# Layer-0 differential attention: gate multiplication moved into the per-head output step, with the projection order and the y-chunk loads rearranged

A Trainium2 kernel in Tile, reviewed for correctness before it was run.

## The reference

~~~python
import math
import jax, jax.numpy as jnp
from jax import lax
import numpy as np
D_MODEL = 1024
BATCH = 1
SEQ = 256
DEPTH = 2
DEC_BATCH = 1
DEC_SEQ = 1024
PAST_LEN = 256
GRID_W = 64
N_MIXERS = 2
MIX_WIDTH = D_MODEL
DA_HEADS = 8
DA_DH = 64
DA_DV = 2 * DA_DH
DA_IN = 2 * DA_HEADS * 2 * DA_DH + DA_HEADS * DA_DV + MIX_WIDTH
MLA_HEADS = 8
MLA_Q_LORA = 384
MLA_KV_LORA = 256
MLA_NOPE = 128
MLA_ROPE = 64
MLA_DV = 128
MLA_IN = MLA_Q_LORA + MLA_KV_LORA + MLA_ROPE + MIX_WIDTH
ROPE_THETA = 10000.0
NORM_EPS = 1e-6
Q_BLOCK = 128
kernel_name = 'diffmla_prefix_diffusion_step'
F32 = jnp.float32
def rmsnorm(x, g):
    xf = x.astype(F32)
    y = xf * lax.rsqrt(jnp.mean(xf * xf, axis=-1, keepdims=True) + NORM_EPS)
    return (y * g.astype(F32)).astype(x.dtype)
def axial_rope(n_tokens, dim):
    rows = n_tokens // GRID_W
    row = jnp.repeat(jnp.arange(rows), GRID_W).astype(F32)
    col = jnp.tile(jnp.arange(GRID_W), rows).astype(F32)
    n_freq = dim // 4
    inv = ROPE_THETA ** (-jnp.arange(n_freq, dtype=F32) / n_freq)
    ang = jnp.concatenate([row[:, None] * inv, col[:, None] * inv], axis=-1)
    return jnp.cos(ang), jnp.sin(ang)
def apply_rope(x, cos, sin):
    shape = (cos.shape[0],) + (1,) * (x.ndim - 3) + (cos.shape[-1],)
    cos = cos.reshape(shape)
    sin = sin.reshape(shape)
    xf = x.astype(F32)
    half = x.shape[-1] // 2
    x1, x2 = xf[..., :half], xf[..., half:]
    out = jnp.concatenate([x1 * cos - x2 * sin, x1 * sin + x2 * cos], axis=-1)
    return out.astype(x.dtype)
def ada_mod(cond, w, b):
    m = jax.nn.silu(cond) @ w + b
    if m.ndim == 2:
        m = m[:, None, :]
    shift, scale, gate = jnp.split(m, 3, axis=-1)
    return shift, scale, gate
def map_query_blocks(fn, q):
    b, s = q.shape[0], q.shape[1]
    if s % Q_BLOCK != 0 or s <= Q_BLOCK:
        return fn(q)
    nb = s // Q_BLOCK
    qb = jnp.swapaxes(q.reshape((b, nb, Q_BLOCK) + q.shape[2:]), 0, 1)
    out = jnp.swapaxes(lax.map(fn, qb), 0, 1)
    return out.reshape((b, s) + out.shape[3:])
def diff_project(h, w_in):
    b, s = h.shape[:2]
    proj = h @ w_in
    nq = DA_HEADS * 2 * DA_DH
    q, k, v, gate = jnp.split(proj, [nq, 2 * nq, 2 * nq + DA_HEADS * DA_DV], axis=-1)
    q = q.reshape(b, s, DA_HEADS, 2, DA_DH)
    k = k.reshape(b, s, DA_HEADS, 2, DA_DH)
    v = v.reshape(b, s, DA_HEADS, DA_DV)
    return q, k, v, gate
def diff_attend(q, k, v, gate, lam, lam_init, g_sub):
    scale = DA_DH ** -0.5
    def block(qb):
        s = jnp.einsum('bqhcd,bkhcd->bhcqk', qb, k, preferred_element_type=F32) * scale
        p = jax.nn.softmax(s, axis=-1)
        w = p[:, :, 0] - lam * p[:, :, 1]
        return jnp.einsum('bhqk,bkhe->bqhe', w.astype(v.dtype), v)
    o = map_query_blocks(block, q)
    o = rmsnorm(o, g_sub) * (1.0 - lam_init)
    b, sq = o.shape[:2]
    return o.reshape(b, sq, MIX_WIDTH) * jax.nn.silu(gate)
def mla_project(h, w_in, g_qa, w_qb, g_kva):
    b, s = h.shape[:2]
    proj = h @ w_in
    q_a, kv_a, k_pe, gate = jnp.split(
        proj, [MLA_Q_LORA, MLA_Q_LORA + MLA_KV_LORA, MLA_Q_LORA + MLA_KV_LORA + MLA_ROPE], axis=-1)
    q = (rmsnorm(q_a, g_qa) @ w_qb).reshape(b, s, MLA_HEADS, MLA_NOPE + MLA_ROPE)
    c_kv = rmsnorm(kv_a, g_kva)
    return q, c_kv, k_pe, gate
def mla_rope(q, k_pe, cos, sin):
    q_pe = apply_rope(q[..., MLA_NOPE:], cos, sin)
    q = jnp.concatenate([q[..., :MLA_NOPE], q_pe], axis=-1)
    return q, apply_rope(k_pe, cos, sin)
def mla_attend(q, c_kv, k_pe, gate, w_kvb):
    b, sk = c_kv.shape[:2]
    kv = (c_kv @ w_kvb).reshape(b, sk, MLA_HEADS, MLA_NOPE + MLA_DV)
    k_nope, v = kv[..., :MLA_NOPE], kv[..., MLA_NOPE:]
    k = jnp.concatenate(
        [k_nope, jnp.broadcast_to(k_pe[:, :, None, :], (b, sk, MLA_HEADS, MLA_ROPE))], axis=-1)
    scale = (MLA_NOPE + MLA_ROPE) ** -0.5
    def block(qb):
        s = jnp.einsum('bqhd,bkhd->bhqk', qb, k, preferred_element_type=F32) * scale
        p = jax.nn.softmax(s, axis=-1)
        return jnp.einsum('bhqk,bkhe->bqhe', p.astype(v.dtype), v)
    o = map_query_blocks(block, q)
    sq = o.shape[1]
    return o.reshape(b, sq, MIX_WIDTH) * jax.nn.silu(gate)
def setup_inputs(seed: int = 0) -> dict:
    key = jax.random.key(seed)
    ks = iter(jax.random.split(key, 32))
    n_diff = (DEPTH + 1) // 2
    n_mla = DEPTH // 2
    def nrm(shape, scale=1.0):
        return jax.random.normal(next(ks), shape, F32) * scale
    def gain(shape):
        return 1.0 + nrm(shape, 0.05)
    return {
        'x_prompt': nrm((BATCH, SEQ, D_MODEL)),
        'x_sample': nrm((DEC_BATCH, DEC_SEQ, D_MODEL)),
        'cache_diff_k': nrm((DEC_BATCH, n_diff, PAST_LEN, DA_HEADS, 2, DA_DH)),
        'cache_diff_v': nrm((DEC_BATCH, n_diff, PAST_LEN, DA_HEADS, DA_DV)),
        'cache_mla_ckv': nrm((DEC_BATCH, n_mla, PAST_LEN, MLA_KV_LORA)),
        'cache_mla_kpe': nrm((DEC_BATCH, n_mla, PAST_LEN, MLA_ROPE)),
        'c': nrm((DEC_BATCH, D_MODEL)),
        'c_ctx': nrm((D_MODEL,)),
        'w_ada': nrm((DEPTH, D_MODEL, 3 * D_MODEL), 0.5 * D_MODEL ** -0.5),
        'b_ada': nrm((DEPTH, 3 * D_MODEL), 0.01),
        'g_pre': gain((DEPTH, D_MODEL)),
        'g_post': gain((DEPTH, D_MODEL)),
        'w_out': nrm((DEPTH, MIX_WIDTH, D_MODEL), MIX_WIDTH ** -0.5),
        'da_w_in': nrm((n_diff, D_MODEL, DA_IN), D_MODEL ** -0.5),
        'da_lam_q1': nrm((n_diff, DA_DH), 0.1),
        'da_lam_k1': nrm((n_diff, DA_DH), 0.1),
        'da_lam_q2': nrm((n_diff, DA_DH), 0.1),
        'da_lam_k2': nrm((n_diff, DA_DH), 0.1),
        'da_g_sub': gain((n_diff, DA_DV)),
        'mla_w_in': nrm((n_mla, D_MODEL, MLA_IN), D_MODEL ** -0.5),
        'mla_g_qa': gain((n_mla, MLA_Q_LORA)),
        'mla_w_qb': nrm((n_mla, MLA_Q_LORA, MLA_HEADS * (MLA_NOPE + MLA_ROPE)), MLA_Q_LORA ** -0.5),
        'mla_g_kva': gain((n_mla, MLA_KV_LORA)),
        'mla_w_kvb': nrm((n_mla, MLA_KV_LORA, MLA_HEADS * (MLA_NOPE + MLA_DV)), MLA_KV_LORA ** -0.5),
    }
def reference(x_prompt, x_sample, cache_diff_k, cache_diff_v, cache_mla_ckv, cache_mla_kpe,
              c, c_ctx, w_ada, b_ada, g_pre, g_post, w_out,
              da_w_in, da_lam_q1, da_lam_k1, da_lam_q2, da_lam_k2, da_g_sub,
              mla_w_in, mla_g_qa, mla_w_qb, mla_g_kva, mla_w_kvb):
    x_ctx = x_prompt
    x_lat = x_sample
    s_lat = x_lat.shape[1]
    rope_da = axial_rope(s_lat, DA_DH)
    rope_mla = axial_rope(s_lat, MLA_ROPE)
    st_dk, st_dv, st_ckv, st_kpe = [], [], [], []
    for i in range(DEPTH):
        j = i // N_MIXERS
        kind = i % N_MIXERS
        sh_c, sc_c, gt_c = ada_mod(c_ctx, w_ada[i], b_ada[i])
        sh_l, sc_l, gt_l = ada_mod(c, w_ada[i], b_ada[i])
        hc = rmsnorm(x_ctx, g_pre[i]) * (1.0 + sc_c) + sh_c
        hl = rmsnorm(x_lat, g_pre[i]) * (1.0 + sc_l) + sh_l
        if kind == 0:
            lam_init = 0.8 - 0.6 * math.exp(-0.3 * i)
            lam = (jnp.exp(jnp.sum(da_lam_q1[j].astype(F32) * da_lam_k1[j].astype(F32)))
                   - jnp.exp(jnp.sum(da_lam_q2[j].astype(F32) * da_lam_k2[j].astype(F32)))
                   + lam_init)
            qc, kc, vc, gc = diff_project(hc, da_w_in[j])
            st_dk.append(kc)
            st_dv.append(vc)
            oc = diff_attend(qc, kc, vc, gc, lam, lam_init, da_g_sub[j])
            ql, kl, vl, gl = diff_project(hl, da_w_in[j])
            ql = apply_rope(ql, *rope_da)
            kl = apply_rope(kl, *rope_da)
            kl = jnp.concatenate([kl, cache_diff_k[:, j]], axis=1)
            vl = jnp.concatenate([vl, cache_diff_v[:, j]], axis=1)
            ol = diff_attend(ql, kl, vl, gl, lam, lam_init, da_g_sub[j])
        else:
            qc, ckv_c, kpe_c, gc = mla_project(hc, mla_w_in[j], mla_g_qa[j], mla_w_qb[j], mla_g_kva[j])
            st_ckv.append(ckv_c)
            st_kpe.append(kpe_c)
            oc = mla_attend(qc, ckv_c, kpe_c, gc, mla_w_kvb[j])
            ql, ckv_l, kpe_l, gl = mla_project(hl, mla_w_in[j], mla_g_qa[j], mla_w_qb[j], mla_g_kva[j])
            ql, kpe_l = mla_rope(ql, kpe_l, *rope_mla)
            ckv_all = jnp.concatenate([ckv_l, cache_mla_ckv[:, j]], axis=1)
            kpe_all = jnp.concatenate([kpe_l, cache_mla_kpe[:, j]], axis=1)
            ol = mla_attend(ql, ckv_all, kpe_all, gl, mla_w_kvb[j])
        x_ctx = x_ctx + gt_c * rmsnorm(oc @ w_out[i], g_post[i])
        x_lat = x_lat + gt_l * rmsnorm(ol @ w_out[i], g_post[i])
    state_diff_k = jnp.stack(st_dk, axis=1)
    state_diff_v = jnp.stack(st_dv, axis=1)
    state_mla_ckv = jnp.stack(st_ckv, axis=1)
    state_mla_kpe = jnp.stack(st_kpe, axis=1)
    return (x_ctx, x_lat, state_diff_k, state_diff_v, state_mla_ckv, state_mla_kpe)
_drawn_inputs = setup_inputs
def setup_inputs(seed=0):
    import zlib
    import numpy as np
    out = dict(_drawn_inputs(seed))
    spreads = {}
    factors = {'cache_mla_kpe': 3.976,
     'b_ada': 2.78,
     'g_post': 2.84,
     'da_lam_q1': 200.0,
     'da_lam_k1': 2.86,
     'da_lam_q2': 2.905,
     'da_g_sub': 4.059,
     'mla_g_qa': 8.0}
    for name, (base, spread) in spreads.items():
        noise = np.random.default_rng([zlib.crc32(name.encode()), seed]).standard_normal(out[name].shape)
        drawn = base * np.exp(spread * noise) if base else spread * noise
        out[name] = __import__('jax').numpy.asarray(drawn.astype(out[name].dtype))
    for name, factor in factors.items():
        out[name] = (out[name] * factor).astype(out[name].dtype)
    return out
~~~

## The kernel before

This version passed the check below.

Parts that the change does not touch are left out, as marked.

~~~python
from contextlib import ExitStack
import concourse.bass as bass
import concourse.tile as tile
from concourse import mybir
from concourse.masks import make_identity
from concourse._compat import with_exitstack
F32 = mybir.dt.float32
F32R = mybir.dt.float32r
BF16 = mybir.dt.bfloat16
AF = mybir.ActivationFunctionType
ALU = mybir.AluOpType
AX = mybir.AxisListType
PSUM = bass.MemoryType.PSUM
DRAM = bass.MemoryType.DRAM
P = 128
D = 1024
KC = 8
H = 8
EPS = 1e-6
NPAIR = 5
CTXP = 4
class Ctx:
    pass
class Feeder:
    def __init__(self, gen):
        self.gen = gen
        self.done = 0.0
    def to(self, ns):
        while self.done < ns:
            v = next(self.gen, None)
            if v is None:
                return
            self.done += v
class Later:
    def __init__(self, every):
        self.every = every
        self.n = 0
        self.queue = []
    def add(self, gen, delay, key=None):
        self.queue.append((self.n + delay, gen, key))
    def tick(self):
        self.n += 1
        if self.n % self.every == 0 and self.queue and self.queue[0][0] <= self.n:
            self.step()
    def step(self):
        if next(self.queue[0][1], self) is self:
            self.queue.pop(0)
            return False
        return True
    def finish(self, key):
        while any(k == key for _, _, k in self.queue):
            self.step()
def drain(gen):
    for _ in gen:
        pass
def f32(ap):
    return ap.bitcast(F32)
class K:
    P1 = "k0 q0 k1 q1 k2 q2 k3 q3"
    P2 = "v1 a0 a1 v2 g0 a2 v3 a3 g1 a4 a5 g2 y3"
    YA = (6, 7)
    YS = [32 + 4 * n for n in range(6)] + [60 + 2 * n for n in range(6)] + [78 + 3 * n for n in range(5)]
    DA, DB, DC = "kqv", "kqkk", "vvv"
    QO, QE, KS, VS = (3, 3, 6, 7), (2, 4, 7, 11), (3, 5, 6, 6), (6, 7, 8, 9, 10, 10, 12)
    HD, HE, ND = 44, 3, 12
    HL = (1, 2, 3, 5, 6, 7)
    AC = 215.0
    WARM = 12
    DP, DT = 1, 3
    ORDER = (0, 1, CTXP, 2, 3)
    OUT0, OUT1 = ((0, 1, CTXP), (2, 3)), (tuple(range(NPAIR)),)
    ORD1 = OUT0[0] + OUT0[1]
    FEV, FOD, FX = (0.4, 0.4, 0.6, 1.0, 2.0, 0.4), (0.1, 0.1, 0.2, 0.3, 0.3, 0.1), (0.0, 0.0, 1.0, 1.6, 0.5, 0.6)
    def __init__(self, tc, I, O):
        self.tc = tc
        self.nc = tc.nc
        self.I = I
        self.O = O
        self.n = 0
    def t(self, pool, shape, tag, dt=F32, bufs=None):
        self.n += 1
        kw = {} if bufs is None else {"bufs": bufs}
        return pool.tile(list(shape), dt, tag=tag, name=f"{tag}_{self.n}", **kw)
    @staticmethod
    def x_pair(pr, lat, ctx):
        rows = lat[0, pr * 256:(pr + 1) * 256] if pr < CTXP else ctx[0]
        return rows.rearrange("(t p) n -> p t n", p=P)
    def constants(self, cp, tmp, ps):
        nc, I = self.nc, self.I
        rb = self.t(tmp, [96, P], "rb")
        vecs = [I["c"][0], I["c_ctx"], I["g_pre"][0], I["g_pre"][1], I["g_post"][0], I["g_post"][1]]
        for i, v in enumerate(vecs):
            nc.scalar.dma_start(rb[8 * i:8 * i + 8, :], v.rearrange("(a p) -> a p", p=P))
        nc.scalar.dma_start(rb[48:96, :], I["b_ada"].rearrange("l (a p) -> (l a) p", p=P))
        idt = self.t(tmp, [P, P], "idt")
        make_identity(nc, idt)
        self.identr = self.t(cp, [P, P], "identr", F32R)
        nc.vector.tensor_copy(self.identr, idt)
        self.ident = f32(self.identr)
        self.mhalf = self.t(cp, [P, 2], "mhalf")
        nc.gpsimd.memset(self.mhalf, -0.5)
        pt = self.t(ps, [P, 512], "pj")
        nc.tensor.transpose(pt[:, 0:96], rb, self.ident[:96, :96])
        self.cols = self.t(cp, [P, 12, 8], "cols")
        nc.vector.tensor_copy(self.cols, pt[:, 0:96].rearrange("p (a b) -> p a b", b=8))
        th = self.t(cp, [P, 2, 8], "th")
        nc.scalar.activation(th, self.cols[:, 0:2, :], AF.Tanh, scale=0.5)
        cc = self.t(cp, [P, 2, 8], "cc")
        nc.vector.tensor_scalar(out=cc, in0=self.cols[:, 0:2, :], scalar1=0.5, scalar2=0.0,
# ... lines 110 to 153 left out
    def ada_item(self, l, ch, pj, pool, mtag):
        W = self.I["w_ada"][l].rearrange("(kc p) n -> p kc n", p=P)
        def load():
            ws = [self.t(self.wp, [P, 512], ("wh", "wl")[k % 2]) for k in range(KC)]
            for k, w in enumerate(ws):
                self.nc.sync.dma_start(w, W[:, k, ch * 512:(ch + 1) * 512])
# ... lines 160 to 185 left out
    def ada_columns(self, l, ch, m, ps, pstag):
# ... lines 187 to 190 left out
        self.ada_put(l, ch // 2, 4 * (ch % 2), pc[:, 0:8].rearrange("p (k c) -> p k c", c=2))
    def ada_put(self, l, sec, k0, src):
        nc = self.nc
        n = src.shape[1]
        o = self.ada[l][:, sec, k0:k0 + n, :]
        br = lambda v: v.unsqueeze(2).to_broadcast([P, n, 2])
        nc.vector.tensor_tensor(out=o, in0=src, in1=br(self.bias1[:, 3 * l + sec, k0:k0 + n]), op=ALU.add)
        if sec > 0:
            nc.vector.tensor_tensor(out=o, in0=o, in1=br(self.cols[:, (2 if sec == 1 else 4) + l, k0:k0 + n]),
                                    op=ALU.mult)
    def rstd(self, pool, ss, n, width=1, tag="rs"):
        nc = self.nc
        v = self.t(pool, [P, width], tag + "v")
        nc.vector.tensor_scalar(out=v, in0=ss, scalar1=1.0 / n, scalar2=EPS, op0=ALU.mult, op1=ALU.add)
        r = self.t(pool, [P, width], tag)
        nc.gpsimd.tensor_tensor(out=r, in0=v, in1=self.mhalf[:, 0:width], op=ALU.pow)
        return r
    def norm_pair(self, xs, pool, sp):
        nc = self.nc
        n = len(xs[0])
        ss = self.t(sp, [P, n, 2], "ss")
        for i, pieces in enumerate(xs):
            for j, x in enumerate(pieces):
                nc.scalar.activation(self.t(pool, [P, D], "junk", BF16)[:, 0:x.shape[1]], x, AF.Square,
                                     accum_out=ss[:, j, i:i + 1])
        if n == 2:
            nc.vector.tensor_tensor(out=ss[:, 0, :], in0=ss[:, 0, :], in1=ss[:, 1, :], op=ALU.add)
        r = self.rstd(sp, ss[:, 0, :], D, 2)
        for i, pieces in enumerate(xs):
            for x in pieces:
# ... lines 221 to 227 left out
    def norm_pair_to_hT(self, xs, l, pair, big, pool, ps, pstag):
        nc = self.nc
        hh, hl = self.hT[pair] = self.big_pair(self.hG, pair)
        cond = 1 if pair == CTXP else 0
        for kk in range(0, KC, 2):
            pt = self.t(ps, [P, 2, 256], pstag)
            for j in range(2):
                for i, pieces in enumerate(xs):
                    x, o = (pieces[0], 0) if len(pieces) == 1 or kk < 6 else (pieces[1], 6)
                    nc.tensor.transpose(pt[:, j, i * P:(i + 1) * P], x[:, (kk + j - o) * P:(kk + j - o + 1) * P],
                                        self.ident)
            for j in range(2):
                k = kk + j
                a = self.ada[l][:, 1, k, cond:cond + 1]
                s = self.ada[l][:, 0, k, cond:cond + 1]
                full = self.t(pool, [P, 256], "hfull", bufs=3 - l)
                nc.scalar.activation(full, pt[:, j, :], AF.Identity, scale=a, bias=s)
                nc.vector.tensor_copy(hh[:, k, :], full)
                nc.vector.tensor_tensor(out=hl[:, k, :], in0=full, in1=f32(hh[:, k, :]), op=ALU.subtract)
            yield kk
    def weights(self, W, cols, kb=2, ks=None):
        nc, wp = self.nc, self.wp
        nk = W.shape[1]
        tot = sum(w for _, w in cols)
        out = []
        for k0 in range(*(ks or (0, nk)), kb):
            kn = min(kb, nk - k0)
            wh = self.t(wp, [P, kn, tot], "wh", F32R)
            wl = self.t(wp, [P, kn, tot], "wl", F32R)
            st = self.t(wp, [P, kn, tot], "wst", bufs=3)
            o = 0
            for off, w in cols:
                nc.sync.dma_start(st[:, :, o:o + w], W[:, k0:k0 + kn, off:off + w])
                o += w
            nc.scalar.copy(wh, st)
            nc.vector.tensor_tensor(out=wl, in0=st, in1=f32(wh), op=ALU.subtract)
            out += [(wh[:, j, :], wl[:, j, :]) for j in range(kn)]
# ... lines 265 to 283 left out
    def weights_x(self, W, cols):
        nc, wp = self.nc, self.wp
        nk = W.shape[1]
        out = []
        for k0 in range(0, nk, 2):
            kn = min(2, nk - k0)
            wh = self.t(wp, [P, 2, kn, P], "wh", F32R)
            wl = self.t(wp, [P, 2, kn, P], "wl", F32R)
            st = self.t(wp, [P, kn, 256], "wst", bufs=3)
            o = 0
            for off, w in cols:
# ... lines 295 to 297 left out
            vh, vl = (w.rearrange("p x k (g d) -> p (k g) x d", g=4) for w in (wh, wl))
            nc.scalar.copy(vh, sv)
            nc.vector.tensor_tensor(out=vl, in0=sv, in1=f32(vh), op=ALU.subtract)
            out += [(wh[:, :, j, :], wl[:, :, j, :]) for j in range(kn)]
# ... lines 302 to 305 left out
    def l0_qk_item(self, kind, hp):
        nc, I, c = self.nc, self.I, self.c
        W = I["da_w_in"][0].rearrange("(kc p) n -> p kc n", p=P)
        dst = (self.qsd if kind == "q" else self.ksd)[hp]
        def put(src, x, t0, n, copy):
            hi = self.t(c.rp, [P, 512], "hi", F32R, bufs=4)[:, 0:n]
            lo = self.t(c.rp, [P, 512], "lo", F32R, bufs=4)[:, 0:n]
            copy(hi, src)
            nc.vector.tensor_tensor(out=lo, in0=src, in1=f32(hi), op=ALU.subtract)
            for j, v in ((0, hi), (1, lo)):
                nc.sync.dma_start(dst[2 * j + x][:, t0:t0 + n], f32(v))
        def turn(raw, t0):
# ... lines 318 to 321 left out
            for x in range(2):
                put(pt[:, x].rearrange("p t k -> p (t k)"), x, t0, 256, nc.scalar.copy)
        def gen(ws):
            if kind == "k":
                cr = self.t(c.stg, [P, 2, 256], "s")
                nc.sync.dma_start(cr, I["cache_diff_k"][0, 0, :, 2 * hp:2 * hp + 2].rearrange(
                    "(t p) h c d -> p t (h c d)", p=P))
                halves = self.t(c.stg, [P, 2, 256], "s")
                for t in range(2):
                    nc.vector.tensor_copy(halves[:, t, :].rearrange("p (x g d) -> p x g d", g=4, x=2),
                                          cr[:, t, :].rearrange("p (g x d) -> p x g d", g=4, x=2))
            for tg in range(2):
                hh, hl = self.hG[tg]
                r = []
                for x in range(2):
# ... lines 337 to 344 left out
                    r.append(self.t(c.rp, [P, 512], f"r{x}", bufs=2))
                    nc.scalar.copy(r[x], ps)
                    if x == 0:
                        yield 693
# ... lines 349 to 375 left out
            if kind == "k":
                mixed, raw = (self.t(c.stg, [P, 2, 256], "s") for _ in range(2))
                nc.scalar.copy(mixed, ps)
                for t in range(2):
                    nc.vector.tensor_copy(raw[:, t, :].rearrange("p (g x d) -> p x g d", g=4, x=2),
# ... lines 381 to 385 left out
            else:
                for x in range(2):
                    put(ps[:, x, :], x, 1024, 256, nc.scalar.copy)
                yield 360
        return lambda: self.weights_x(W, [((0 if kind == "q" else 1024) + hp * 256, 256)]), gen
    def l0_tok_item(self, kind, hp, each=None):
        nc, I, c = self.nc, self.I, self.c
        W = I["da_w_in"][0].rearrange("(kc p) n -> p kc n", p=P)
        def gen(ws):
            for pr in range(NPAIR):
# ... lines 396 to 409 left out
                else:
                    g = self.t(c.stg, [P, 2, 256], "s")
                    nc.scalar.activation(g, ps, AF.Tanh, scale=0.5)
                    nc.vector.scalar_tensor_tensor(out=g, in0=g, scalar=1.0, in1=ps, op0=ALU.add, op1=ALU.mult)
                    nc.sync.dma_start(self.gdram[pr].rearrange("(t p) n -> p t n", p=P)[:, :, hp * 256:(hp + 1) * 256],
                                      g)
                if each:
# ... lines 417 to 420 left out
        return lambda: self.weights(W, [((2048 if kind == "v" else 3072) + hp * 256, 256)]), gen
    def l0_split_v(self, hp, src, slot):
        nc, c = self.nc, self.c
        hi, lo = (self.t(c.stg, [P, 2, 256], "s", F32R) for _ in range(2))
        nc.scalar.copy(hi, src)
        nc.vector.tensor_tensor(out=lo, in0=src, in1=f32(hi), op=ALU.subtract)
        for o, v in zip(self.vd[hp], (hi, lo)):
            nc.sync.dma_start(o[:, slot:slot + 2, :], f32(v))
    def l0_cached_v(self, hp):
        cr = self.t(self.c.stg, [P, 2, 256], "s")
        self.nc.sync.dma_start(cr, self.I["cache_diff_v"][0, 0, :, 2 * hp:2 * hp + 2].rearrange(
            "(t p) h d -> p t (h d)", p=P))
        self.l0_split_v(hp, cr, 8)
    def l0_put_v(self, hp, pr, ps):
        nc = self.nc
        self.l0_split_v(hp, ps, 2 * pr if pr < CTXP else 10)
        if pr == CTXP:
            raw = self.t(self.c.stg, [P, 2, 256], "s")
            nc.scalar.copy(raw, ps)
            nc.sync.dma_start(self.O["dv"][0, 0, :, 2 * hp:2 * hp + 2].rearrange("(t p) h d -> p t (h d)", p=P), raw)
    def l0_v_part(self, ps, pr, ws, k0, kn):
# ... lines 442 to 457 left out
    def l0_load_v(self, h):
        nc, c = self.nc, self.c
        o = h % 2 * P
        v = [self.t(c.vp, [P, 12, P], f"v{x}", F32R) for x in "hl"]
        for t, src in zip(v, self.vd[h // 2]):
            nc.sync.dma_start(f32(t), src[:, :, o:o + P])
        return v
    def l0_load_q(self, h, pr):
# ... lines 466 to 468 left out
        for o in range(2):
            for b in range(4):
                src = self.qsd[h // 2][b ^ 2 * o][r:r + 64, pr * 256:(pr + 1) * 256]
                nc.sync.dma_start(f32(q)[32 * b:32 * b + 32, :, o, :], src.rearrange("(c d) t -> d c t", c=2))
        return q
    def l0_scores(self, u, q, ks):
        nc, c = self.nc, self.c
        kl = ks
        if u.pr == CTXP:
            S = self.t(c.sp, [P, 4, 256], "S")
# ... lines 479 to 494 left out
            for j in range(4):
                nc.scalar.activation(e[:, j * 256:(j + 1) * 256], S[:, j, :], AF.Exp, bias=bias[:, j:j + 1],
                                     scale=0.125, accum_out=u.Z[:, j:j + 1])
            u.es = e
            yield
# ... lines 500 to 506 left out
        A = []
        for cc in range(2):
            S = self.t(c.sp, [P, 1024], "S")
# ... lines 510 to 524 left out
        for cc in range(2):
            nc.scalar.activation(u.es[cc][:, 0:1024], A[cc], AF.Exp, bias=bias[:, cc:cc + 1], scale=0.125,
                                 accum_out=u.zA[:, cc:cc + 1])
            nc.scalar.activation(u.es[cc][:, 1024:1280], mid[:, cc, :], AF.Exp, bias=bias[:, cc:cc + 1],
                                 scale=0.125, accum_out=u.Z[:, cc:cc + 1])
        yield
    def l0_weigh(self, u):
        nc, c = self.nc, self.c
        Z = u.Z
        if u.pr == CTXP:
            rz = self.t(c.st, [P, 4], "rzx", bufs=1)
            nc.vector.reciprocal(rz, Z)
            cf = self.t(c.st, [P, 2], "cfx", bufs=1)
            nc.vector.scalar_tensor_tensor(out=cf, in0=Z[:, 0:4:2], scalar=self.neglam, in1=rz[:, 1:4:2],
                                           op0=ALU.mult, op1=ALU.mult)
            for i in range(2):
                w = u.es[:, (2 * i + 1) * 256:(2 * i + 2) * 256]
                nc.vector.scalar_tensor_tensor(out=w, in0=w, scalar=cf[:, i:i + 1],
                                               in1=u.es[:, 2 * i * 256:(2 * i + 1) * 256], op0=ALU.mult, op1=ALU.add)
            u.rz = [rz[:, 0:1], rz[:, 2:3]]
            return
        nc.vector.tensor_tensor(out=Z, in0=Z, in1=u.zA, op=ALU.add)
        rz = self.t(c.st, [P, 2], "rz", bufs=6)
        nc.vector.reciprocal(rz, Z)
        cf = self.t(c.st, [P, 1], "cf")
        nc.vector.scalar_tensor_tensor(out=cf, in0=Z[:, 0:1], scalar=self.neglam, in1=rz[:, 1:2],
                                       op0=ALU.mult, op1=ALU.mult)
        e0, w = u.es
        for c0, cn in u.groups:
            sl = slice(c0 * P, (c0 + cn) * P)
            nc.vector.scalar_tensor_tensor(out=w[:, sl], in0=w[:, sl], scalar=cf, in1=e0[:, sl],
                                           op0=ALU.mult, op1=ALU.add)
        u.rz = [rz[:, 0:1]]
        u.e = w
    def l0_turn_ctx(self, u):
        nc, c = self.nc, self.c
        u.pth, u.ptl = ([self.t(c.pt, [P, 2, 256], f"pt{x}2", F32R)] for x in "hl")
        tp = self.t(c.tp, [P, 2, 256], "pj")
        for i in range(2):
            for j in range(2):
                o = (2 * i + 1) * 256 + j * P
                nc.tensor.transpose(tp[:, j, i * P:(i + 1) * P], u.es[:, o:o + P], self.ident)
        nc.scalar.copy(u.pth[0], tp)
        nc.vector.tensor_tensor(out=u.ptl[0], in0=tp, in1=f32(u.pth[0]), op=ALU.subtract)
    def p_transpose(self, u):
        nc, c = self.nc, self.c
        for g, (c0, cn) in enumerate(u.groups):
            tp = self.t(c.tp, [P, 4, P], c.ttag)
            for j in range(cn):
                nc.tensor.transpose(tp[:, j, :], u.e[:, (c0 + j) * P:(c0 + j + 1) * P], self.ident)
            hi = u.pth[g][:, 0:cn, u.i * P:(u.i + 1) * P]
            nc.scalar.copy(hi, tp[:, 0:cn, :])
            nc.vector.tensor_tensor(out=u.ptl[g][:, 0:cn, u.i * P:(u.i + 1) * P], in0=tp[:, 0:cn, :], in1=f32(hi),
                                    op=ALU.subtract)
            yield
    def l0_values(self, u, rz, vh, vl, feed):
        nc, c = self.nc, self.c
        h, pr = u.h, u.pr
        lat = pr < CTXP
        nch = 10 if lat else 2
        pv = self.t(c.tp, [P, 512], "pj")
        for ch in range(nch):
            g, j = ch // 4, ch % 4
            vs = ch if lat else 10 + ch
            self.mm3(pv[:, 0:256], (vh[:, vs, :], vl[:, vs, :]), (u.pth[g][:, j, :], u.ptl[g][:, j, :]),
                     ch == 0, ch == nch - 1)
        oT = self.t(c.st, [P, 256], "oT", bufs=1)
        nc.scalar.copy(oT, pv[:, 0:256])
        feed()
        for i in range(2):
            nc.tensor.transpose(pv[:, 256 + i * P:256 + (i + 1) * P], oT[:, i * P:(i + 1) * P], self.ident)
        y = self.t(c.st, [P, 2, P], "y", bufs=1)
        ss = self.t(c.st, [P, 2], "oss")
        nc.scalar.copy(y, pv[:, 256:512].rearrange("p (t d) -> p t d", t=2))
        yield
        for i in range(2):
            nc.scalar.activation(oT[:, i * P:(i + 1) * P], y[:, i, :], AF.Square,
                                 scale=rz[i], accum_out=ss[:, i:i + 1])
        r = self.rstd(c.st, ss, P, 2, tag="ors")
        for i in range(2):
            nc.vector.tensor_scalar(out=y[:, i, :], in0=y[:, i, :], scalar1=r[:, i:i + 1], scalar2=rz[i],
                                    op0=ALU.mult, op1=ALU.mult)
        nc.sync.dma_start(self.ydram[pr].rearrange("(t p) n -> p t n", p=P)[:, :, h * P:(h + 1) * P], y)
    def units(self):
        units = []
        for h in range(H):
            for pr in range(NPAIR):
                nch = 10 if pr < CTXP else 2
                groups = [(g, min(4, nch - g)) for g in range(0, nch, 4)]
                for i in range(2):
                    u = Ctx()
                    u.h, u.pr, u.i, u.groups = h, pr, i, groups
                    units.append(u)
        return units
    def l0_units(self):
        units = []
        for h in range(H):
            for pr in self.ORDER:
                for i in range(2 if pr < CTXP else 1):
                    u = Ctx()
                    u.h, u.pr, u.i, u.groups = h, pr, i, [(0, 4), (4, 4), (8, 2)]
                    u.first = len(units) % 9 == 0
                    units.append(u)
        return units
    def pt_tiles(self, u, prev):
        c = self.c
        if u.i == 0:
            u.pth = [self.t(c.pt, [P, 4 if i < 2 else 2, 256], f"pth{i}", F32R) for i in range(len(u.groups))]
            u.ptl = [self.t(c.pt, [P, 4 if i < 2 else 2, 256], f"ptl{i}", F32R) for i in range(len(u.groups))]
        else:
            u.pth, u.ptl = prev.pth, prev.ptl
    def y_chunk(self, pr, kk, late=None, alt=False):
        nc, c = self.nc, self.c
        if late:
            y, g = (self.t(late, [P, 2, 256], "xt", bufs=3) for j in range(2))
        elif alt:
            y, g = (self.t(self.wp, [P, 2, 256], "wst", bufs=3) for j in range(2))
        else:
            yg = self.t(c.kst, [P, 2, 2, 256], "kl", bufs=4)
            y, g = yg[:, 0], yg[:, 1]
        for o, src in ((y, self.ydram), (g, self.gdram)):
            nc.sync.dma_start(o, src[pr].rearrange("(t p) n -> p t n", p=P)[:, :, kk * 256:(kk + 1) * 256])
        yield 1
        nc.vector.tensor_tensor(out=y, in0=y, in1=g, op=ALU.mult)
        yield 1
        if late:
            yield 1
        if pr not in self.yT:
            self.yT[pr] = self.big_pair(self.yG, pr)
        hh, hl = self.yT[pr]
        pt = self.t(c.pj, [P, 2, 256], "pj")
        for j in range(2):
            for i in range(2):
                nc.tensor.transpose(pt[:, j, i * P:(i + 1) * P], y[:, i, j * P:(j + 1) * P], self.ident)
        nc.scalar.activation(hh[:, 2 * kk:2 * kk + 2, :], pt, AF.Copy, scale=self.gsub)
        nc.vector.scalar_tensor_tensor(out=hl[:, 2 * kk:2 * kk + 2, :], in0=pt, scalar=self.gsub,
                                       in1=f32(hh[:, 2 * kk:2 * kk + 2, :]), op0=ALU.mult, op1=ALU.subtract)
        yield 440
    def gate_y_item(self, hp, more):
        self.gated = -1
        def each(pr):
            self.gated = pr
        load, gate = self.l0_tok_item("g", hp, each)
        def gen(ws):
            gs = [self.y_chunk(pr, kk, alt=(3 * pr + kk) % 2) for pr in range(NPAIR) for kk in range(3)]
            at = self.YS
            def step(n):
                for j in range(3):
                    if 0 <= n - j < len(gs):
                        next(gs[n - j], None)
                return 440 if n >= 2 else 0
            n = cnt = 0
            for v in self.chain([(lambda: ws, gate)] + more):
                cnt += 1
                while n < len(at) and cnt >= at[n]:
                    v += step(n)
                    n += 1
                yield v
            for n in range(n, len(gs) + 2):
                yield step(n)
        return load, gen
    def l0_items(self):
        c = self.c
        self.yT, self.yG, self.rest = {}, {}, []
        mods = [(0, 4), (0, 5)] + [(1, j) for j in range(6)]
        def item(x):
            k, j = x[0], int(x[1])
            if k in "qk":
                return self.l0_qk_item(k, j), 32 * 693 + 16 * 360 + (880 if k == "k" else 0)
            if k == "a":
                return self.ada_item(*mods[j], lambda: c.pj, lambda: c.stg, "s"), KC * self.AC + 600
            if k == "y":
                more = [item(f"a{n}") for n in self.YA]
                return self.gate_y_item(j, [it for it, _ in more]), 80 * 360 + 15 * 440 + sum(t for _, t in more)
            return self.l0_tok_item(k, j), 80 * 360
        return [item(x) for x in (self.P1 + " " + self.P2).split()]
    def l0_heads(self, items):
        c = self.c
# ... lines 703 to 735 left out
        for n, u in enumerate(units):
# ... lines 737 to 767 left out
            if u.i or u.pr == CTXP:
                rz = u.rz * 1 if u.pr == CTXP else units[n - 1].rz + u.rz
                post = self.l0_values(u, rz, *vs[h], lambda: feed(f[4]))
                next(post)
            else:
# ... lines 773 to 786 left out
    def gp_rows(self, out, l, cond, ps, pstag):
        nc = self.nc
        for half in range(2):
            pt = self.t(ps, [P, 4, P], pstag)
            for j in range(4):
                nc.tensor.transpose(pt[:, j, :], self.ada[l][:, 2, 4 * half + j, cond:cond + 1].to_broadcast([P, P]),
                                    self.ident)
            pv = pt.rearrange("p a b -> p (a b)")
            for o, a, b in ([(out[0][:, 0:512], 0, 512)] if half == 0 else
                            [(out[0][:, 512:768], 0, 256), (out[1], 256, 512)]):
                nc.scalar.copy(o, pv[:, a:b])
        return out
    def gp_tile(self, pool, cond):
        gp = self.t(pool, [P, D], f"gp{cond}")
        return gp[:, 0:768], gp[:, 768:1024]
    def out_items(self, l, groups, yT, zp, pool, sp, pj, gps, after):
        nc = self.nc
        W = self.I["w_out"][l].rearrange("(kc p) n -> p kc n", p=P)
        zs, sss = {}, {}
        def item(n, prs):
            def gen(ws):
                for pr in prs:
                    gp = gps.get(1 if pr == CTXP else 0)
                    if n == 0:
                        zs[pr] = self.t(zp, [P, 2, 768], f"z{pr}")
                        sss[pr] = self.t(zp, [P, 4, 2], f"zss{pr}")
                    ss = sss[pr]
                    yh, yl = yT[pr]
                    for tiles in [(0,), (1,)] if l and n == 3 and pr == NPAIR - 1 else [(0, 1)]:
# ... lines 816 to 821 left out
                        for i in tiles:
                            nc.scalar.activation(self.t(pool, [P, D], "junk", BF16)[:, 0:256], ps[:, i, :], AF.Square,
                                                 accum_out=ss[:, n, i:i + 1])
                        zn = zs[pr][:, :, n * 256:(n + 1) * 256] if n < 3 else None
                        if n < 3 and gp is None:
                            nc.scalar.copy(zn, ps)
                        elif n < 3:
                            nc.vector.tensor_tensor(
                                out=zn, in0=ps, op=ALU.mult,
                                in1=gp[0][:, n * 256:(n + 1) * 256].unsqueeze(1).to_broadcast([P, 2, 256]))
                        if n == 2:
                            for j in (1, 2):
                                nc.vector.tensor_tensor(out=ss[:, 0, :], in0=ss[:, 0, :], in1=ss[:, j, :], op=ALU.add)
                            nc.vector.tensor_scalar(out=ss[:, 0, :], in0=ss[:, 0, :], scalar1=1.0 / D,
                                                    scalar2=EPS, op0=ALU.mult, op1=ALU.add)
                        after(n, pr, tiles, (zs[pr], ps, ss, gp))
                    if pr == prs[-2]:
                        yield None
            return lambda: self.weights(W, [(n * 256, 256)]), gen
        return [item(n, prs) for prs in groups for n in range(4)]
    def residual(self, zz, tiles, x0, xt, gp, pool, sp):
        nc = self.nc
        z, ps, ss, scaled = zz
        lo, hi = tiles[0], tiles[-1] + 1
        v = self.t(sp, [P, 2], "rsv")[:, 0:hi - lo]
        nc.vector.scalar_tensor_tensor(out=v, in0=ss[:, 3, lo:hi], scalar=1.0 / D, in1=ss[:, 0, lo:hi],
                                       op0=ALU.mult, op1=ALU.add)
        r = self.t(sp, [P, 2], "rs")[:, 0:hi - lo]
        nc.gpsimd.tensor_tensor(out=r, in0=v, in1=self.mhalf[:, 0:hi - lo], op=ALU.pow)
        for i in tiles:
            ri = r[:, i - lo:i - lo + 1]
            tmp = self.t(pool, [P, 256], "ztmp")
            nc.vector.scalar_tensor_tensor(out=tmp, in0=ps[:, i, :], scalar=ri, in1=gp[1],
                                           op0=ALU.mult, op1=ALU.mult)
            nc.vector.tensor_tensor(out=xt[:, i, :], in0=xt[:, i, :], in1=tmp, op=ALU.add)
            if scaled is None:
                nc.vector.scalar_tensor_tensor(out=z[:, i, :], in0=z[:, i, :], scalar=ri, in1=gp[0],
# ... lines 859 to 863 left out
    def l1_tok_item(self, cols, pj, evac, before):
        W = self.I["mla_w_in"][0].rearrange("(kc p) n -> p kc n", p=P)
# ... lines 866 to 880 left out
    def split_T(self, ps, pstag, srcs, out, nb):
        nc = self.nc
        for b0 in range(0, nb, 2):
            bn = min(2, nb - b0)
            pt = self.t(ps, [P, 2, 256], pstag)
            for b in range(bn):
                for i, src in enumerate(srcs):
                    nc.tensor.transpose(pt[:, b, i * P:(i + 1) * P], src[:, (b0 + b) * P:(b0 + b + 1) * P], self.ident)
            hi = out[:, 0, b0:b0 + bn, :]
            nc.scalar.copy(hi, pt[:, 0:bn, :])
            nc.vector.tensor_tensor(out=out[:, 1, b0:b0 + bn, :], in0=pt[:, 0:bn, :], in1=f32(hi), op=ALU.subtract)
            yield
    def row_norm(self, x, n, grow, sp, pool, tag, w):
        nc = self.nc
        ss = self.t(sp, [P, 1], "ss")
        junk = self.t(pool, [P, w], tag, BF16)
        nc.scalar.activation(junk[:, 0:n], x, AF.Square, accum_out=ss)
        r = self.rstd(sp, ss, n)
        nc.vector.scalar_tensor_tensor(out=x, in0=x, scalar=r, in1=grow, op0=ALU.mult, op1=ALU.mult)
    def l1_items(self, c1, c2, later, switch):
# ... lines 901 to 906 left out
        def ev_kva(pr, ps):
            raw = self.t(c1.pool, [P, 2, 256], "kva", bufs=2)
            nc.scalar.copy(raw, ps)
            for i in range(2):
                self.row_norm(raw[:, i, :], 256, gk, c1.sp, c1.pool, "junk", D)
# ... lines 912 to 923 left out
        def kp_split(kpe, slot):
# ... lines 925 to 927 left out
            def store():
                pt = self.t(tp, [P, 2, 256], "tp")
                for o in range(2):
                    for i in range(2):
                        nc.tensor.transpose(pt[:, o, i * P:(i + 1) * P].bitcast(F32R),
                                            ks[:, i, o:o + 2, :].rearrange("p a d -> p (a d)"), self.identr)
                nc.scalar.copy(m.kpA[:, slot * P:(slot + 2) * P], pt[:, 0, :])
                nc.vector.tensor_copy(m.kpB[:, slot * P:(slot + 2) * P], pt[:, 1, :])
                yield
            later.add(store(), 12)
        def ev_q2(pr, ps):
            if pr == 0:
                switch()
                second()
            nc.scalar.copy(c2.qa[pr][:, :, 256:384], ps[:, :, 0:128])
            kpe = self.t(c2.pool, [P, 2, 64], "kpe", bufs=3)
            nc.vector.tensor_copy(kpe, ps[:, :, 128:192])
# ... lines 945 to 953 left out
        def ev_q1(pr, ps):
            qa = c2.qa[pr]
            nc.scalar.copy(qa[:, :, 0:256], ps)
            for i in range(2):
                self.row_norm(qa[:, i, :], 384, c2.gq, c2.sp, c2.pool, "rjunk", 384)
            later.add(self.split_T(tp, "tp", [qa[:, 0, :], qa[:, 1, :]], m.qaT[pr], 3), 12, ("qa", pr))
        W = I["mla_w_in"][0].rearrange("(kc p) n -> p kc n", p=P)
        def gate_item(h):
            def gen(ws):
                yield None
                for s in range(0, NPAIR, 2):
# ... lines 965 to 973 left out
                    gh = self.t(c2.pool, [P, 2, 256], "gTh")[:, 0:n, :]
                    nc.scalar.activation(g, ps[:, 0:n, :], AF.Tanh, scale=0.5)
                    nc.scalar.activation(gh, ps[:, 0:n, :], AF.Copy, scale=0.5)
                    nc.vector.scalar_tensor_tensor(out=g, in0=g, scalar=1.0, in1=gh, op0=ALU.add, op1=ALU.mult)
                    for j in range(n):
# ... lines 979 to 981 left out
        def qpe_item(g):
            def gen(ws):
# ... lines 984 to 986 left out
                def table(pr):
                    rt = self.t(self.wp, [P, 2, 256], "wst", bufs=3)
                    nc.sync.dma_start(rt, I["ropeT"][:, :, pr * 256:(pr + 1) * 256])
                    return rt
                for pr in range(NPAIR):
# ... lines 992 to 1003 left out
                    if pr < CTXP:
                        cos, sin = (rt[:, j, :].unsqueeze(1).to_broadcast([P, 2, 256]) for j in range(2))
                        r = tile(0)
                        t = self.t(c2.pool, [P, 2, 256], "gTh")
                        nc.scalar.copy(r, ps)
                        nc.vector.tensor_tensor(out=t, in0=r, in1=sin, op=ALU.mult)
                        nc.vector.tensor_tensor(out=r, in0=r, in1=cos, op=ALU.mult)
                        nc.vector.tensor_tensor(out=r[:, 0, :], in0=r[:, 0, :], in1=t[:, 1, :], op=ALU.subtract)
                        nc.vector.tensor_tensor(out=r[:, 1, :], in0=r[:, 1, :], in1=t[:, 0, :], op=ALU.add)
                    nc.scalar.copy(hi, r)
                    nc.vector.tensor_tensor(out=lo, in0=r, in1=f32(hi), op=ALU.subtract)
                    for j, v in enumerate((hi, lo)):
# ... lines 1016 to 1091 left out
    def l1_scores(self, u, kn, qn, qpe):
# ... lines 1093 to 1104 left out
        Z = self.t(c.st, [P, 2], "Z")
# ... lines 1106 to 1112 left out
        if lat:
            S = self.t(c.sp, [P, 1024], "S")
# ... lines 1115 to 1225 left out
    def run(self, ctx):
        tc, nc = self.tc, self.nc
        c = self.c = Ctx()
        pool = lambda st, name, bufs=1, **kw: st.enter_context(
            tc.tile_pool(name=name, bufs=bufs, reuse_waits="tile", **kw))
        cp = pool(ctx, "const")
        dp = ctx.enter_context(tc.tile_pool(name="dram", bufs=1, space=DRAM))
# ... lines 1233 to 1247 left out
        with ExitStack() as s1:
# ... lines 1249 to 1256 left out
            W = self.I["w_ada"][0].rearrange("(kc p) n -> p kc n", p=P)
# ... lines 1258 to 1489 left out
_INS = ['x_prompt', 'x_sample', 'cache_diff_k', 'cache_diff_v', 'cache_mla_ckv', 'cache_mla_kpe',
# ... lines 1491 to 1493 left out
_OUTS = [('xc', (1, 256, 1024)), ('xl', (1, 1024, 1024)), ('dk', (1, 1, 256, 8, 2, 64)), ('dv', (1, 1, 256, 8, 128)),
# ... lines 1495 to 1509 left out
def host_tables():
# ... lines 1511 to 1513 left out
    return {"rope": tab, "ropeT": np.ascontiguousarray(np.tile(tr, (1, 4, 1)).transpose(1, 0, 2))}
def kernel(**inputs):
# ... lines 1516 to 1523 left out
    for name, a in arrays.items():
        ins[name] = nc.dram_tensor(f"in_{name}_dram", a.shape, mybir.dt.from_np(a.dtype), kind="ExternalInput").ap()
    for i, (n, shape) in enumerate(_OUTS):
        outs[n] = nc.dram_tensor(f"out_{i}_dram", shape, F32, kind="ExternalOutput").ap()
# ... lines 1528 to 1532 left out
~~~

## The change

For heads 2 to 7 the output step now loads the matching gate slice and applies it in the same vector instruction as the RMS scale, so most y chunks no longer load a gate or multiply by it. The softmax reciprocal moves into the PSUM evacuation as the scale of an `AF.Copy`. The filler order becomes `v1 g1 v2 g2 a0 v3 g3 ... y0`, so gates 1 to 3 are ready before their heads read them. Gate 0 is computed last, beside the y chunks, and only chunks with `kk == 0` still multiply by it.

~~~diff
--- before.py
+++ after.py
@@ -56,9 +56,9 @@
 def f32(ap):
     return ap.bitcast(F32)
 class K:
     P1 = "k0 q0 k1 q1 k2 q2 k3 q3"
-    P2 = "v1 a0 a1 v2 g0 a2 v3 a3 g1 a4 a5 g2 y3"
+    P2 = "v1 g1 v2 g2 a0 v3 g3 a1 a2 a3 a4 a5 y0"
     YA = (6, 7)
     YS = [32 + 4 * n for n in range(6)] + [60 + 2 * n for n in range(6)] + [78 + 3 * n for n in range(5)]
     DA, DB, DC = "kqv", "kqkk", "vvv"
     QO, QE, KS, VS = (3, 3, 6, 7), (2, 4, 7, 11), (3, 5, 6, 6), (6, 7, 8, 9, 10, 10, 12)
@@ -582,8 +582,11 @@
         h, pr = u.h, u.pr
         lat = pr < CTXP
         nch = 10 if lat else 2
         pv = self.t(c.tp, [P, 512], "pj")
+        if h > 1:
+            gt = self.t(c.stg, [P, 2, P], "s")
+            nc.sync.dma_start(gt, self.gdram[pr].rearrange("(t p) n -> p t n", p=P)[:, :, h * P:(h + 1) * P])
         for ch in range(nch):
             g, j = ch // 4, ch % 4
             vs = ch if lat else 10 + ch
             self.mm3(pv[:, 0:256], (vh[:, vs, :], vl[:, vs, :]), (u.pth[g][:, j, :], u.ptl[g][:, j, :]),
@@ -594,17 +597,22 @@
         for i in range(2):
             nc.tensor.transpose(pv[:, 256 + i * P:256 + (i + 1) * P], oT[:, i * P:(i + 1) * P], self.ident)
         y = self.t(c.st, [P, 2, P], "y", bufs=1)
         ss = self.t(c.st, [P, 2], "oss")
-        nc.scalar.copy(y, pv[:, 256:512].rearrange("p (t d) -> p t d", t=2))
+        for i in range(2):
+            nc.scalar.activation(y[:, i, :], pv[:, 256 + i * P:256 + (i + 1) * P], AF.Copy, scale=rz[i])
         yield
         for i in range(2):
             nc.scalar.activation(oT[:, i * P:(i + 1) * P], y[:, i, :], AF.Square,
-                                 scale=rz[i], accum_out=ss[:, i:i + 1])
+                                 accum_out=ss[:, i:i + 1])
         r = self.rstd(c.st, ss, P, 2, tag="ors")
         for i in range(2):
-            nc.vector.tensor_scalar(out=y[:, i, :], in0=y[:, i, :], scalar1=r[:, i:i + 1], scalar2=rz[i],
-                                    op0=ALU.mult, op1=ALU.mult)
+            if h > 1:
+                nc.vector.scalar_tensor_tensor(out=y[:, i, :], in0=y[:, i, :], scalar=r[:, i:i + 1], in1=gt[:, i, :],
+                                               op0=ALU.mult, op1=ALU.mult)
+            else:
+                nc.vector.tensor_scalar(out=y[:, i, :], in0=y[:, i, :], scalar1=r[:, i:i + 1], scalar2=None,
+                                        op0=ALU.mult)
         nc.sync.dma_start(self.ydram[pr].rearrange("(t p) n -> p t n", p=P)[:, :, h * P:(h + 1) * P], y)
     def units(self):
         units = []
         for h in range(H):
@@ -635,18 +643,20 @@
             u.pth, u.ptl = prev.pth, prev.ptl
     def y_chunk(self, pr, kk, late=None, alt=False):
         nc, c = self.nc, self.c
         if late:
-            y, g = (self.t(late, [P, 2, 256], "xt", bufs=3) for j in range(2))
+            y, g = self.t(late, [P, 2, 256], "xt", bufs=3), None
         elif alt:
-            y, g = (self.t(self.wp, [P, 2, 256], "wst", bufs=3) for j in range(2))
+            y = self.t(self.wp, [P, 2, 256], "wst", bufs=3)
+            g = None if kk else self.t(self.wp, [P, 2, 256], "wst", bufs=3)
         else:
             yg = self.t(c.kst, [P, 2, 2, 256], "kl", bufs=4)
             y, g = yg[:, 0], yg[:, 1]
-        for o, src in ((y, self.ydram), (g, self.gdram)):
+        for o, src in ((y, self.ydram), (g, self.gdram))[:1 if kk else 2]:
             nc.sync.dma_start(o, src[pr].rearrange("(t p) n -> p t n", p=P)[:, :, kk * 256:(kk + 1) * 256])
         yield 1
-        nc.vector.tensor_tensor(out=y, in0=y, in1=g, op=ALU.mult)
+        if kk == 0:
+            nc.vector.tensor_tensor(out=y, in0=y, in1=g, op=ALU.mult)
         yield 1
         if late:
             yield 1
         if pr not in self.yT:
~~~

## The check

The check is the build for the chip, then a run in the instruction-level simulator with its race detector on. The run must end, and the outputs must be finite and agree with the reference within bounds. The ways it can end:

A. it passes
B. a data race: two accesses to the same memory (SBUF, PSUM or DRAM) that nothing orders, a PSUM bank conflict among them
C. a semaphore race: a wait that different increments can meet, or an increment or clear that is not ordered with a wait and can change what the wait sees
D. deadlock or hang: instructions wait on each other for ever, whether the build finds the cycle, the simulator stops, or the run times out
E. NaN or inf turns up in an output or on the way
F. wrong values: finite, but they differ from the reference by more than the check allows
G. a read of memory that was never written or still holds another tile's data, or an access out of bounds
H. the build refuses the kernel: no space, an operand or instruction that the hardware rules do not allow, or a check of the builder such as low-precision accumulation
I. the chip stops the program with an error

## The review, before the run

The main risk is the order in which code writes and reads `gdram`. Tile orders accesses as the code issues them. A load issued before the matching store becomes a write-after-read pair and returns whatever the DRAM held.

**Gate reads in `l0_values` (h > 1).** These need `g1`, `g2` and `g3` to be issued early enough.
- Item costs are v and g 80*360 = 28800, and a 8*215+600 = 2320. The last item is 28800+6600+4640 = 40040, so P2 totals 226760.
- Spread evenly over 72 units, this is about 3150 per unit, assuming P1 is finished before the heads.
- `g1` ends at 57600 (unit 18.3), `g2` at 115200 (36.6) and `g3` at 175120 (55.6).
- The last pair written is the context pair. `ORDER` consumes it at units 22, 40 and 58.
- Pair 0 of `g3` is stored near unit 48 and read at unit 55.
- `v2` ends near unit 27 and `v3` near unit 46, before heads 4 and 6 start at units 36 and 54.
- This is plausible, with a smallest margin of about 2.4 units. The feeder's exact distribution is not shown.

**Gate reads in `y_chunk`, kk == 0.** This is the place that deserves the least trust. The item that was `y3` is now `y0`.
- Under `y3` the running gate was columns 768:1024, and the interleaved chunks kk 0..2 read columns 0:768, which were already complete.
- Under `y0` the running gate is columns 0:256, which is what the kk = 0 chunks read. `YS` was not changed.
- The gate generator walks `for pr in range(NPAIR)`. Its cost of 80*360 means 16 steps per pair, so the stores are issued around counts 16, 32, 48, 64 and 80.
- Chunk number is 3*pr+kk. `step(n)` first advances `gs[n]`, which issues its loads at count `YS[n]`.
- Chunk 0 (pr 0): 32 against 16, safe.
- Chunk 3 (pr 1): 44 against 32, safe.
- Chunk 6 (pr 2): 60 against 48, safe.
- Chunk 9 (pr 3): 66 against 64, safe by two.
- Chunk 12 (pr 4, context): `78 + 3 * n` at n = 0 gives **78 against 80**. The load is issued with two matmul steps of the context gate still to come.

Nothing else fills `gdram[4][:, 0:256]`, because `g1`..`g3` write columns 256:1024. `self.gated` is not consulted in `gate_y_item.step` or in `y_chunk`. The later gate store only waits for this load.

The chunk therefore reads never-written DRAM, which the simulator fills with NaN. It multiplies `y` by that and transposes it into `yT[4]`. From there it would reach the context output `xc`. The hidden yield lines could rescue this only if a pair yielded fewer than 16 times. The cost of 80*360 argues against that.

**Slots.** `gt` takes a "s" slot of `c.stg` from its DMA until the final multiply. That multiply depends on no later "s" tile, so ready work can release the slot. In `y_chunk` the late and alternate paths take fewer tiles than before. No new tag is added and `gt` is smaller than the other "s" tiles, so SBUF space does not grow.

**PSUM.** `pv` is read by ScalarE in two halves instead of one, both after the transposes. Tile serialises the same-bank accesses of TensorE and ScalarE within `pv`, so no new collision appears.

**Numerics.** Copying with `scale=rz[i]`, squaring without a scale, and multiplying by `r` is algebraically the old result. `AF.Copy` with a per-partition scale is already used with `self.gsub`. The Trainium skill's page "ScalarE: Activation LUTs" also allows a pointer scale. The gate's factor of two is unchanged, since the same stored gate is used.

**Shapes and operands.** `gt` is [128, 2, 128] and matches the sliced source. The new `scalar_tensor_tensor` reads SBUF operands starting at partition 0. For kk > 0 the unused half of `yg` is neither written nor read.

**Semaphores.** Tile generates all of them, and no manual counts change.

The remaining doubt is how an unwritten DRAM read is reported: as the read itself, or as the NaN it yields.

Chances: A 11%, B 2%, C 1%, D 4%, E 31%, F 4%, G 43%, H 3%, I 1%.
Forecast: G

## The result

The version produced NaN or inf.

~~~text
NonfiniteError: g4_10_69 has 65536 nan elements, 100%
~~~

## The repair

A later version passed the same check. Against the failing version:

~~~diff
--- before.py
+++ after.py
@@ -670,19 +670,19 @@
         nc.vector.scalar_tensor_tensor(out=hl[:, 2 * kk:2 * kk + 2, :], in0=pt, scalar=self.gsub,
                                        in1=f32(hh[:, 2 * kk:2 * kk + 2, :]), op0=ALU.mult, op1=ALU.subtract)
         yield 440
     def gate_y_item(self, hp, more):
         self.gated = -1
         def each(pr):
             self.gated = pr
         load, gate = self.l0_tok_item("g", hp, each)
         def gen(ws):
-            gs = [self.y_chunk(pr, kk, alt=(3 * pr + kk) % 2) for pr in range(NPAIR) for kk in range(3)]
+            gs = [self.y_chunk(pr, kk, alt=(3 * pr + (kk + 2) % 3) % 2) for pr in range(NPAIR) for kk in (1, 2, 0)]
             at = self.YS
             def step(n):
                 for j in range(3):
                     if 0 <= n - j < len(gs):
                         next(gs[n - j], None)
                 return 440 if n >= 2 else 0
             n = cnt = 0
             for v in self.chain([(lambda: ws, gate)] + more):
                 cnt += 1
~~~

## Why

**The fault.** The last filler item changed from `y3` to `y0`, but the schedule `YS` and the chunk order in `gate_y_item` did not change with it. The running gate item now produces columns 0:256 of every `gdram[pr]`. These are the only gate columns that `y_chunk` still loads: `((y, self.ydram), (g, self.gdram))[:1 if kk else 2]` keeps the gate load only for `kk == 0`.

**The arithmetic.** The gate generator walks `for pr in range(NPAIR)` and stores a pair's gate once that pair's projection is done. Its cost `80 * 360` over five pairs gives 16 steps per pair. The store for pair 4 therefore comes no earlier in code than about count 80.

The failing list `for pr in range(NPAIR) for kk in range(3)` puts chunk (4, 0) at index 12. `step(12)` makes the first `next` on that chunk, and this issues its loads. It fires at `YS[12]`, the first value of `78 + 3 * n`, which is 78. The load of `gdram[4]` columns 0:256 thus stands in code before the only store to those columns, because `g1` to `g3` write 256:1024.

Tile orders accesses by the order in which the code issues them. The pair becomes a write after a read: the store waits for the load, and the load waits for no store. `self.gated` is set by `each`, but the printed `step` and `y_chunk` do not consult it.

In the earlier order the running gate was columns 768:1024 and the chunks in this loop read 0:768, whose items had already been issued. The same count of 78 was harmless there.

**The message.** `g4_10_69 has 65536 nan elements, 100%` fits this load:
- 65536 is 128 * 2 * 256, the size of the gate load in `y_chunk`.
- The new `gt` load in `l0_values` is [128, 2, 128], or 32768 elements, so it does not fit.
- The name `g4` fits a gate buffer of pair 4.
- 100% fits a slice of which nothing had been written, as expected when its only store comes later.

**The repair.** `for kk in (1, 2, 0)` moves each pair's gate-reading chunk to the last of its three places. The kk = 0 chunks now have indices 2, 5, 8, 11 and 14, with counts 40, 52, 64, 70 and 84. The stores come at about 16, 32, 48, 64 and 80. The load of pair 4 now follows its store in code, so Tile makes it wait. This cures the order and does not merely quiet the check. Chunks 1 and 2 can move forward because they load no gate; their heads have already applied it.

The change to `alt` does not remove the NaN. `(3 * pr + (kk + 2) % 3) % 2` is the parity of the place in the new list, so it keeps the two staging buffers alternating as before.

**Not settled.** The exact step between the last matmul and the store is inferred from the cost, not read from a line. So is the link from the name `g4_10_69` to `gdram[4]`. Moving only `YS[12]` past the store would be another way; it was not run.

## On a chip

Yes, by the code: the load is issued before the only store to those columns and nothing makes it wait, so the chip would multiply the context rows of head 0 and head 1 by whatever that DRAM held. The result could be finite and silently wrong. This rests on the order in the code; no chip run is shown.

## The review in hindsight

The review found the cause and chose another letter. The deciding step was to compare each kk = 0 chunk's count with its pair's store, ending in "**78 against 80**". It named `gdram[4][:, 0:256]`, the buffer and slice that the size and name in the message point to, and noted that `self.gated` is not consulted in `step` or `y_chunk`.

The letter went wrong at the end: "The remaining doubt is how an unwritten DRAM read is reported: as the read itself, or as the NaN it yields." It put 43% on G and 31% on E. Its own sentence, "never-written DRAM, which the simulator fills with NaN", already described the E path. G's wording also covers memory that was never written, so the letter turned on how the check reports such a read. The check flagged the NaN in the `g4` data itself, before it could travel to `xc`.

The review cleared the `gt` loads only as "plausible", with margins that rest on the feeder's pacing. The message does not implicate them.

## What to carry to other kernels

When a producer item is moved so that a different slice is made last, recount every consumer's issue point against the new producer's store, not the old one. Tile orders only what the code has already issued: a load placed before its store is a write after a read, and no wait is added for the data. A fixed schedule list such as `YS` has to be rechecked whenever the order of producers or consumers changes; here the repair kept `YS` and reordered the chunks. Unwritten DRAM can show up as NaN in the loaded data, and the element count in the message helps identify which load it was.
